# A change to a kernel

A Trainium2 kernel in raw Bass. Each change is traced through the code before it is run; then its result is given, and at the end why.

## The inputs

From the reference program:

~~~python
D_MODEL = 1024
BATCH = 1
SEQ = 512
DEPTH = 2
N_HEADS = 16
N_KV_HEADS = 4
HEAD_DIM = 64
GROUP = N_HEADS // N_KV_HEADS
ATTN_WIDTH = N_HEADS * HEAD_DIM
KV_WIDTH = N_KV_HEADS * HEAD_DIM
WINDOW = 128
BLOCK = 128
ATTN_IN = 2 * ATTN_WIDTH + 2 * KV_WIDTH
POOL_WIDTH = D_MODEL
POOL_WINDOWS = (2, 4, 8, 16)
N_POOL_GROUPS = len(POOL_WINDOWS)
POOL_GC = POOL_WIDTH // N_POOL_GROUPS
POOL_IN = 2 * POOL_WIDTH
N_MIXERS = 2
N_A = (DEPTH + 1) // 2
N_B = DEPTH // 2
EPS = 1e-6
CHUNK = 64
Q_BLOCK = 128
ROPE_THETA = 10000.0
SB_HEAD_DIM = 64
SB_WIDTH = D_MODEL // 2
SB_HEADS = SB_WIDTH // SB_HEAD_DIM
DF_HEAD_DIM = 64
DF_WIDTH = D_MODEL - SB_WIDTH
DF_HEADS = DF_WIDTH // (2 * DF_HEAD_DIM)
MIX_WIDTH = SB_WIDTH + DF_WIDTH
PROJ_WIDTH = 3 * SB_WIDTH + 3 * DF_WIDTH
D_FF = 4 * D_MODEL
_drawn_inputs = setup_inputs
def setup_inputs(seed=0):
    out = dict(first_inputs(seed))
    for name, value in second_inputs(seed + 1).items():
        if name != "x":
            out[name + "_2"] = value
    return out
def setup_inputs(seed=0):
    import zlib
    import numpy as np
    out = dict(_drawn_inputs(seed))
    spreads = {}
    factors = {'attn_sinks': 8.0,
     'attn_norm_2': 4.056,
     'subln_norm_2': 7.766,
     'lam_q2_2': 8.0,
     'mlp_norm_2': 3.682,
     'final_norm_2': 2.845}
    for name, (base, spread) in spreads.items():
        noise = np.random.default_rng([zlib.crc32(name.encode()), seed]).standard_normal(out[name].shape)
        drawn = base * np.exp(spread * noise) if base else spread * noise
        out[name] = __import__('jax').numpy.asarray(drawn.astype(out[name].dtype))
    for name, factor in factors.items():
        out[name] = (out[name] * factor).astype(out[name].dtype)
    return out
~~~

## The kernel

This version passes the check below. Parts that the changes do not touch are left out, as marked.

~~~python
import math
from contextlib import ExitStack
import concourse.bass as bass
from concourse import mybir
F32 = mybir.dt.float32
F32R = mybir.dt.float32r
BF16 = mybir.dt.bfloat16
ALU = mybir.AluOpType
ACT = mybir.ActivationFunctionType
P = 128
EPS = 1e-6
NEG = -1e30
# ... lines 13 to 16 left out
        before = self.n.get(name, 0)
        self.n[name] = before + k
        return before
def make_plan(depth):
    tally = Tally()
# ... lines 22 to 34 left out
        elif k in ("sb_pv", "sb_o", "df_sq"):
# ... lines 36 to 39 left out
    plan = {}
# ... lines 41 to 58 left out
    for l in range(depth):
# ... lines 60 to 76 left out
        for d in range(4):
            first = 4 * (5 + 3 * d)
# ... lines 79 to 82 left out
            out_ = at(first + 14, op="df_pv", d=d)
            at(first + 14, op="df_sq", d=d, of=out_)
            at(first + 18, op="df_f", d=d)
        for p in range(4):
            first = 4 * (18 + 2 * p)
            for i, when in enumerate((0, 2, 5)):
                at(first + when, op="sb_qk", p=p, i=i, last=p == 3 and i == 2)
            for i in range(5):
                at(first + 6 + i, op="sb_t", p=p, i=i)
            out_ = at(first + 11, op="sb_pv", p=p, i=0)
            at(first + 12, op="sb_o", p=p, of=out_)
        order = ["df_f", "df_t", "sb_t", "df_qk", "sb_qk", "df_pv", "sb_pv", "df_sq", "sb_o"]
        for position, step in sorted(todo, key=lambda x: (x[0], order.index(x[1]["op"]))):
            step["part"] = position % 4
# ... lines 97 to 102 stand in the diff
    return plan
def build(nc, x, norm_g, attn_w_in, attn_sinks, attn_w_out, pool_w_in, pool_w_mix, pool_scale,
          pool_w_out, final_g, w_in_2, w_o_2, attn_norm_2, subln_norm_2, lam_q1_2, lam_k1_2,
          lam_q2_2, lam_k2_2, mlp_norm_2, w_ff1_2, w_ff2_2, final_norm_2, rope_table, out):
    S, D = x.shape[1], x.shape[2]
    KT = D // P
    NB = S // P
    DEPTH = w_in_2.shape[0]
    FF = w_ff1_2.shape[2]
    BLOCKS = FF // D
    plan = make_plan(DEPTH)
    LAST_T = plan["tiles"]
    NS = S + NB
# ... lines 116 to 118 left out
    CHUNKS = [(0, 512, [3]), (512, 512, [2, 0]), (1024, 256, [1])]
    ORD = {3: 0, 2: 1, 0: 2, 1: 3}
    POOL_LOW = {0: range(18, 26), 1: range(18, 26)}
    G_NORM, G_FINAL, G_SCALE, G_ATTN, G_MLP, G_LAST, G_SUB = 0, 16, 24, 32, 48, 64, 72
    GROWS = G_SUB + DEPTH
    G_MID = GROWS
    with ExitStack() as ctx:
        def sb(name, shape, dt=F32, c=ctx):
            return c.enter_context(nc.sbuf_tensor(name, shape, dt))
        def sem(name):
# ... lines 129 to 135 stand in the diff
        ident = sb("ident", [P, P])
        mean_w = sb("mean_w", [P, P])
        eps_w = sb("eps_w", [P, P])
        mask_df = sb("mask_df", [P, 512])
        inv_n = sb("inv_n", [P, PAD])
        grow = sb("grow", [GROWS, P])
        gain = sb("gain", [P, GROWS + KT])
        sink = sb("sink", [P, 16])
        lamw = sb("lamw", [P, 64])
        lamd = sb("lamd", [P, 2 * DEPTH])
        lame = sb("lame", [P, 2 * DEPTH])
        neglam = sb("neglam", [P, DEPTH])
        sq = sb("sq", [P, 2, S])
        acc = sb("acc", [P, S])
        rstd, res_rstd, nt = sb("rstd", [P, NS]), sb("res_rstd", [P, NS]), sb("nt", [P, NS])
        small = sb("small", [P, 64])
        tb = sb("tb", [P, 2, S])
        lamv = tb[:, 0, 0:4 * DEPTH * 64].rearrange("p (v n) -> p v n", v=4)
        U = ctx.enter_context(nc.psum_tensor("U", [P, 2, 512], F32))
        Z = ctx.enter_context(nc.psum_tensor("Z", [P, 2048], F32))
        T = ctx.enter_context(nc.psum_tensor("T", [P, 512], F32))
        O = ctx.enter_context(nc.psum_tensor("O", [P, 512], F32))
# ... lines 158 to 162 left out
        v0 = sb("v0", [P, NB, 256], c=a0)
# ... lines 164 to 166 left out
        a0.close()
        a1 = ExitStack()
        pad = sb("pad", [P, 6, PAD + S], c=a1)
        pf = sb("pf", [P, 2, S], c=a1)
        sz = sb("sz", [P, KT, S], c=a1)
# ... lines 172 to 188 stand in the diff
        cs_landed = sem("cs_landed")
        hi_done, lo_done, lo_pool_done = sem("hi_done"), sem("lo_done"), sem("lo_pool_done")
        psum_done, result_taken = sem("psum_done"), sem("result_taken")
        const_f, const_ready = sem("const_f"), sem("const_ready")
        mean_ready = sem("mean_ready")
        gain_done, gain_ready = sem("gain_done"), sem("gain_ready")
        lam_dot, lam_exp = sem("lam_dot"), sem("lam_exp")
        normed_hi_ready, normed_ready = sem("normed_hi_ready"), sem("normed_ready")
        second_hi_ready, second_ready = sem("second_hi_ready"), sem("second_ready")
        xt_ready = sem("xt_ready")
        first_landed, first_hi_done, first_lo_done, xt_copied = (sem(n) for n in ("first_landed", "first_hi_done", "first_lo_done", "xt_copied"))
        sq_ready, acc_done = sem("sq_ready"), sem("acc_done")
        rsqrt_ready, rstd_done = sem("rsqrt_ready"), sem("rstd_done")
        z_done, z_free = sem("z_done"), sem("z_free")
        p0_done, p0_free = sem("p0_done"), sem("p0_free")
        o_done, o_free = sem("o_done"), sem("o_free")
        negm_ready, exp_done, probs_ready = sem("negm_ready"), sem("exp_done"), sem("probs_ready")
        sigmoid_ready, zo_ready = sem("sigmoid_ready"), sem("zo_ready")
        product_ready, pair_ready = sem("product_ready"), sem("pair_ready")
        rope_shifted, rope_done = sem("rope_shifted"), sem("rope_done")
        df_weights_ready, sub_squares_ready = sem("df_weights_ready"), sem("sub_squares_ready")
        sub_ms_ready, sub_rsqrt_ready, df_out_ready = sem("sub_ms_ready"), sem("sub_rsqrt_ready"), sem("df_out_ready")
# ... lines 211 to 216 stand in the diff
        freed, wo_tiles = {}, set()
        for name, part in plan.items():
            if name in ("attn", "pool") or name[0] == "layer":
                for s in part:
                    freed[s["t"]] = s["r"] + s["n"] * (2 if s["kind"][-1] == "v" and s["t"] % 2 == 0 else 1)
                    if s["kind"] == "wo":
                        wo_tiles.add(s["t"])
            elif name[0] == "ff":
                for i in range(16 * BLOCKS):
# ... lines 226 to 230 left out
        MID = 2
# ... lines 232 to 235 left out
        for l in range(DEPTH):
            for w in plan["layer", l]:
                if w["kind"] in ("dfk", "dfq"):
                    rope_of[l, w["kind"], w["j"]] = rope_of_result[w["r"]] = len(rope_of) + 1
        def raw_view(t):
            k = 4 if t in wo_tiles else 8
            n = 4 * 256 // k
# ... lines 243 to 248 stand in the diff
            return [T[:], Z[:, 1536:2048], O[:], Z[:, 0:512], Z[:, 1024:1536], U[:, 0, :], U[:, 1, :], T[:]][m]
        def swa_scores(head, n):
            w = P if n == 0 else 256
            c = P if n == 0 else 256 * (n % 2)
            if n < 2:
                return Z[:, 1024 * head + c:1024 * head + c + w]
            return Z[:, 1024 * head + 512 + c:1024 * head + 512 + c + w]
        def swa_part(head, n):
# ... lines 257 to 259 left out
        pool_tiles = [plan["layer", l][at]["t"] + 2 for l in range(DEPTH) for at in POOL_LOW[l]]
        last_round, second_round = ({(l, st["p"]): st for l in range(DEPTH) for s in plan["layer", l] for st in s["steps"]
# ... lines 262 to 264 left out
        def scores(st, head, n):
            c0 = 1024 * (round_of(st) % 2) + 512 * head + (384 if n == 0 else 0)
            return Z[:, c0:c0 + P * (n + 1)]
        def round_scores(st):
            c0 = 1024 * (round_of(st) % 2)
            return Z[:, c0:c0 + 1024].rearrange("p (h n) -> p h n", h=2)[:, :, 0:CHUNKS[st["i"]][1]]
        def round_weights(st):
            c0, cn, _ = CHUNKS[st["i"]]
# ... lines 273 to 279 left out
        def lo_count(t):
            return t + 1 - sum(u <= t for u in pool_tiles)
        def wait_low(engine, t):
            if t in pool_tiles:
                engine.wait_ge(lo_pool_done, pool_tiles.index(t) + 1)
            else:
                engine.wait_ge(lo_done, lo_count(t))
# ... lines 287 to 290 left out
        def rows(w, c0, n=256):
            return w[:, c0:c0 + n].rearrange("(k p) n -> p k n", p=P)
        def pair_sources():
            w = attn_w_in[0]
            cols = [1024, 1280] + [256 * i for i in range(4)] + [1536 + 256 * i for i in range(4)]
            out_ = [rows(w, c) for c in cols]
# ... lines 297 to 324 left out
        def _(sp):
# ... lines 326 to 329 left out
            def load(p, src, phase, parity):
# ... lines 331 to 336 left out
                dst = raw[:, parity, :].rearrange("p (k n) -> p k n", k=k)
# ... lines 338 to 347 left out
            for l in range(DEPTH):
# ... lines 349 to 351 left out
                with sp.Fori(0, BLOCKS) as b:
                    for i in range(8):
                        if i < 4:
                            src = w_ff1_2[l][:, bass.ds(b * D + 256 * i, 256)].rearrange("(k p) n -> p k n", p=P)
                        else:
                            c = 256 * (i - 4)
                            src = w_ff2_2[l][bass.ds(b * D, D), c:c + 256].rearrange("(k p) n -> p k n", p=P)
# ... lines 359 to 366 left out
        def _(pool):
            g = nc.gpsimd
            def low_part(t):
# ... lines 370 to 372 left out
                src, shape = raw_view(t)
# ... lines 374 to 434 left out
        def _(act):
# ... lines 436 to 442 left out
            def conv(t, loop=None):
                if loop is None:
                    if t >= LAST_T:
                        return
                    act.wait_ge(raw_landed[t // 2 % 2], 16 * (t // 4 + 1))
                    if t >= 4:
                        act.wait_ge(psum_done, freed[t - 4])
                else:
                    act.wait_ge(raw_landed[t // 2 % 2], loop * 64 + 16 * (t // 4 + 1))
                    act.wait_ge(psum_done, loop * 16 + (loop_r[0] + t - 3))
                src, shape = raw_view(t)
                a.activation(w_slot(WH, t, shape), src, ACT.Copy).then_inc(hi_done, 1)
# ... lines 455 to 481 left out
            def prep(row, kt, r, dst=XH, mid=False):
                act.wait_ge(result_taken, r + 1)
                if row is not None:
                    a.activation(dst[:, kt, :], xT[:, kt, :], ACT.Copy, scale=gain[:, row + kt:row + kt + 1]).then_inc(normed_hi_ready, 1)
                for i in range(2 if mid else 1):
                    n = count["sq"]
                    if n >= 2:
                        act.wait_ge(acc_done, n - 1)
                    kw = dict(scale=gain[:, G_FINAL + kt:G_FINAL + kt + 1]) if i else {}
                    a.activation(sq[:, n % 2, :], xT[:, kt, :], ACT.Square, **kw).then_inc(sq_ready, 1)
                    count["sq"] += 1
# ... lines 493 to 686 left out
            for s in plan["pool"]:
# ... lines 688 to 698 left out
                if kind == "mix":
# ... lines 700 to 702 left out
                    for i in range(4):
                        act.wait_ge(result_taken, s["r"] + i + 1)
                        mh(tb[:, i % 2, :], 2 * i + j, XH)
                if kind == "out":
                    prep(G_MID, j, s["r"], dst=MH, mid=True)
            for l in range(DEPTH):
                for at, s in enumerate(plan["layer", l]):
                    t, j = s["t"], s["j"]
                    layer_slot(s, l, plan["layer", l][at - 1] if 1 <= at <= 17 else None)
                    if s["kind"] == "wo" and s["second"]:
                        for i in range(2):
                            prep(G_MLP + 8 * l, 2 * (j - 4) + i, s["r"] + i, dst=MH)
# ... lines 715 to 731 stand in the diff
                ff_block(BLOCKS - 1, last=True)
            stat(plan["last_stat"], S)
            act.wait_ge(rstd_done, 2)
            for m in range(1, 2 * NB, 2):
                n, c = m % NB, 512 * (m // NB)
                act.wait_ge(y_done, m + 1)
                a.activation(yrow[:, n, c:c + 512], y_bank(m), ACT.Copy, scale=rstd[:, S + n:S + n + 1]).then_inc(y_act, 1)
        @block.vector
        def _(dve):
# ... lines 741 to 747 left out
            def conv(t, loop=None):
                if loop is None:
                    if t >= LAST_T:
                        return
                    dve.wait_ge(raw_landed[t // 2 % 2], 16 * (t // 4 + 1))
                    dve.wait_ge(hi_done, t + 1)
                    if t >= 4:
                        dve.wait_ge(psum_done, freed[t - 4])
                else:
                    dve.wait_ge(raw_landed[t // 2 % 2], loop * 64 + 16 * (t // 4 + 1))
                    dve.wait_ge(hi_done, loop * 16 + (t + 1))
                    dve.wait_ge(psum_done, loop * 16 + (loop_r[0] + t - 3))
                src, shape = raw_view(t)
                v.tensor_tensor(w_slot(WL, t, shape), src, w_slot(WH, t, shape).bitcast(F32), ALU.subtract).then_inc(lo_done, 1)
            def prep_lo(row, kt, to=(XH, XL)):
                count["xh"] += 1
                dve.wait_ge(normed_hi_ready, count["xh"])
                v.scalar_tensor_tensor(out=to[1][:, kt, :], in0=xT[:, kt, :], scalar=gain[:, row + kt:row + kt + 1],
                                       in1=to[0][:, kt, :].bitcast(F32), op0=ALU.mult, op1=ALU.subtract).then_inc(normed_ready, 1)
            def stat(st, c0=0):
# ... lines 768 to 770 left out
                c1 = NS if st.get("columns") else S
                y, t = (res_rstd if st.get("res") else rstd)[:, c0:c1], nt[:, c0:c1]
                after(v.scalar_tensor_tensor(out=t, in0=y, scalar=-0.5, in1=y, op0=ALU.mult, op1=ALU.mult))
                v.tensor_tensor(t, t, Z[:, c0:c1], ALU.mult).then_inc(z_free, 1)
                dve.wait_ge(z_free, st["z"] + 1)
# ... lines 776 to 793 left out
            def swa_softmax_a(st):
# ... lines 795 to 798 left out
                for i in range(2):
                    h, b = 2 * j + i, 8 * i
                    for n in range(NB):
                        lo_, hi_ = swa_part(i, n)
# ... lines 803 to 809 left out
            def swa_softmax_b(st):
                j = st["pair"]
                for i in range(2):
# ... lines 813 to 816 left out
                    for n in range(NB):
                        lo_, hi_ = swa_part(i, n)
# ... lines 819 to 821 left out
            def swa_evict(st, i):
                c0, c1 = swa_round(i)
# ... lines 824 to 836 left out
            def df_max(st, l):
# ... lines 838 to 850 left out
                c0, c1 = ((0, 2), (2, 6), (6, 8))[i]
# ... lines 852 to 1046 left out
            def add_x(ps, kt, last, r):
                i = v.tensor_tensor(xT[:, kt, :], xT[:, kt, :], ps, ALU.add)
                i.then_inc(result_taken, 1)
                if last:
                    dve.wait_ge(result_taken, r + 1)
# ... lines 1052 to 1113 left out
            def pooled(j):
# ... lines 1115 to 1118 left out
                src, sh = 2 + j % 2, 2
                while sh < w:
                    dst = 5 if src == 4 else 4
                    after(v.tensor_tensor(pad[:, dst, PAD:], pad[:, src, PAD:], pad[:, src, PAD - sh:PAD + S - sh], ALU.add))
                    src, sh = dst, 2 * sh
# ... lines 1124 to 1130 left out
            for s in plan["pool"]:
# ... lines 1132 to 1143 left out
                ps = result(r)
# ... lines 1145 to 1149 left out
                elif kind == "mix":
                    for i in range(4):
                        if i:
                            ps = result(r + i)
# ... lines 1154 to 1168 left out
            def take(s, i, l):
# ... lines 1170 to 1173 left out
                ps = result(r + i)
                rb = rstd[:, 0:S]
                if kind in ("dfk", "dfq"):
# ... lines 1177 to 1180 left out
                    dve.wait_ge(result_taken, r + 1)
                    v.tensor_tensor(qk[kind][:, j, :], tb[:, 0, :], qk[kind][:, j, :], ALU.add).then_inc(rope_done, 1)
                elif kind == "sbk":
                    v.tensor_tensor(qk[kind][:, j, :], ps, rb, ALU.mult).then_inc(result_taken, 1)
                elif kind == "sbq":
                    v.scalar_tensor_tensor(out=qk[kind][:, j, :], in0=ps, scalar=0.125, in1=rb, op0=ALU.mult, op1=ALU.mult).then_inc(result_taken, 1)
                elif kind in ("dfv", "sbv"):
                    n = 2 * (j % 2) + i
                    c = 256 * (j // 2)
                    v.tensor_scalar(qk[kind][:, n, c:c + 256], ps[:, 0:256], rstd[:, S + n:S + n + 1], None, ALU.mult).then_inc(result_taken, 1)
                elif kind == "wo":
                    if l == 0 and j == 0 and i == 0:
                        dve.wait_ge(xt_ready, KT)
# ... lines 1194 to 1203 left out
            def finish(s, l):
# ... lines 1205 to 1208 left out
                for st in s["steps"]:
                    if st["op"] == "stat":
                        stat(st)
                        if not st.get("res"):
                            v.tensor_tensor(keys[:, 0, :], keys[:, 0, :], rstd[:, 0:S], ALU.mult)
                            for i in range(2):
                                after(v.tensor_tensor(cs[:, i, :], cs[:, i, :], rstd[:, 0:S], ALU.mult))
            for l in range(DEPTH):
# ... lines 1217 to 1219 left out
                    before = plan["layer", l][at - 1] if 1 <= at <= 17 else None
                    layer_slot(s, l, at, before, at not in POOL_LOW[l] and not s.get("second"))
                    if at >= 17:
                        finish(s, l)
                t0, r0 = plan["ff", l]
# ... lines 1225 to 1250 stand in the diff
                ff_block(BLOCKS - 1, last=True)
                count["mh"] += 8 * BLOCKS
                count["usq"] += 8 * BLOCKS
            stat(plan["last_stat"], S)
            dve.wait_ge(rstd_done, 2)
            for m in range(0, 2 * NB, 2):
                n, c = m % NB, 512 * (m // NB)
                dve.wait_ge(y_done, m + 1)
                v.tensor_scalar(yrow[:, n, c:c + 512], y_bank(m), rstd[:, S + n:S + n + 1], None, ALU.mult).then_inc(y_dve, 1)
        @block.tensor
        def _(pe):
            mm = nc.tensor.matmul
            def begin(r, loop=None):
                if r < KT + 2:
                    if r >= KT:
                        pe.wait_ge(result_taken, r - KT + 1)
                    elif r == KT - 1:
                        pe.wait_ge(gain_ready, 1)
                elif loop is None:
                    if r >= 2:
                        pe.wait_ge(result_taken, r - 1)
                else:
                    pe.wait_ge(result_taken, loop * 16 + (r - 1))
                return U[:, r % 2, :]
            def three(o, wh, wl, xh, xl, first, last, **kw):
                mm(o, wl, xh, start=first, stop=False, **kw)
                mm(o, wh, xl, start=False, stop=False, **kw)
                return mm(o, wh, xh, start=False, stop=last, **kw)
            def tile_parts(s, kts=None, ready=None):
                kind, t, r = s["kind"], s["t"], s["r"]
                a, al = operands[s["operand"]]
                def part(i):
# ... lines 1283 to 1288 left out
                    if kind == "wo":
                        res, k0 = r + i // 2, 2 * (i % 2)
                        o = begin(res) if i % 2 == 0 else U[:, res % 2, :]
                        base = 0 if s["second"] else 4
                        for k in range(k0, k0 + 2):
                            if ready and i < 2:
                                pe.wait_ge(second_ready, ready[k])
# ... lines 1296 to 1306 left out
                    elif kind[-1] == "v":
# ... lines 1308 to 1310 left out
                        t2 = t - t % 2
                        s2 = t2 % 4
# ... lines 1313 to 1327 left out
                                pe.wait_ge(ready["sem"], ready[k])
# ... lines 1329 to 1361 left out
            def swa_qk(st):
# ... lines 1363 to 1366 left out
                for n in range(NB):
                    k0 = max(n - 1, 0) * P
# ... lines 1369 to 1372 left out
            def swa_t(st, i):
                c0, c1 = swa_round(i)
# ... lines 1375 to 1397 left out
                    ready = {"sem": normed_ready, **{k: k + 1 for k in range(8)}}
                if kind == "out" and s["j"] == 0:
                    ready = {"sem": second_ready, **{k: k + 1 for k in range(8)}}
# ... lines 1401 to 1419 left out
                    ready = {"sem": normed_ready, **{k: 8 + k + 1 for k in range(8)}}
# ... lines 1421 to 1424 left out
                    ready = {"sem": second_ready, **{c: 16 + n + 1 for n, c in enumerate(kts)}}
# ... lines 1426 to 1454 left out
            def df_turn(st, l):
                d, i = st["d"], st["i"]
                c0, cn, _ = CHUNKS[i]
# ... lines 1458 to 1462 left out
            def sb_turn(st, l):
# ... lines 1464 to 1466 left out
                for k in range(4):
                    if i < 4:
                        head, c0, _ = sb_t_part(i)
# ... lines 1470 to 1485 left out
            def sb_pv(st, l):
# ... lines 1487 to 1489 left out
                pe.wait_ge(result_taken, pair_slot(l, "sbv", 1 + 2 * (p // 2))["r"] + 2)
                pe.wait_ge(o_free, st["o"])
# ... lines 1492 to 1498 left out
            def df_f(st, l):
                pe.wait_ge(df_out_ready, 4 * l + st["d"] + 1)
                pe.wait_ge(p0_free, st["p0"])
# ... lines 1502 to 1504 left out
            m_seen = 24
            for l in range(DEPTH):
                for s in plan["layer", l]:
                    ready = None
                    if s["kind"] == "dfk" and s["j"] == 0:
                        ready = {"sem": normed_ready, **{k: 16 + 16 * l + k + 1 for k in range(8)}}
# ... lines 1511 to 1530 left out
                                sb_pv(st, l)
                        parts[part]()
                    for st in s["steps"]:
                        if st["op"] == "stat":
# ... lines 1535 to 1556 stand in the diff
                m_seen += 8 * BLOCKS
            def y_turn(m):
                half, n = m // NB, m % NB
                for k in range(4):
                    pe.wait_ge(xt_ready, KT + 4 * half + k + 1)
                    i = nc.tensor.transpose(y_bank(m)[:, P * k:P * k + P], xf[:, 4 * half + k, P * n:P * n + P], ident[:])
                i.then_inc(y_done, 1)
# ... lines 1564 to 1569 stand in the diff
            pe.wait_ge(sq_ready, sum(squares))
            for n in range(NB):
                q = slice(P * n, P * n + P)
                mm(Z[:, 512 + n:513 + n], acc[:, q], mean_w[:, 0:1], start=True, stop=False)
                i = mm(Z[:, 512 + n:513 + n], sq[:, (KT - 1) % 2, q], mean_w[:, 0:1], start=False, stop=True)
            i.then_inc(z_done, 1)
            for m in range(NB, 2 * NB):
                if m > NB:
                    pe.wait_ge(result_taken, r0 + 16 * BLOCKS)
                if m == 2 * NB - 1:
# ... lines 1580 to 1604 left out
~~~

## The check

Each version is built for the chip and then run in the instruction-level simulator with its race detector on. The run must end, and the outputs must be finite and agree with the reference within bounds. A version can fail by a data race, a semaphore race, a deadlock, NaN or inf, wrong values, a read of memory that it has not written, or a refusal by the build. The simulator fills memory that was never written with NaN and refuses most reads of bytes that still belong to an earlier tile.

## Change 1, to the kernel above

~~~diff
--- before.py
+++ after.py
@@ -97,6 +97,7 @@
             s[position // 4]["steps"].append(use_in_place(step))
         plan["ff_stat", l] = use(op="stat")
         plan["ff", l] = (tally.take("t", 64), tally.take("r", 64))
+        plan["ff_free", l] = tuple(tally.n[k] for k in ("z", "p0", "o"))
     plan["last_stat"] = use(op="stat", columns=True)
     plan["o"] = tally.n["o"]
     plan["tiles"] = tally.n["t"]
@@ -129,7 +130,11 @@
             return ctx.enter_context(nc.semaphore(name))
         xT = sb("xT", [P, KT, S])
         XH, XL = sb("XH", [P, KT, S], F32R), sb("XL", [P, KT, S], F32R)
-        MH, ML = sb("MH", [P, KT, S], F32R), sb("ML", [P, KT, S], F32R)
+        m0 = ExitStack()
+        MH = sb("MH", [P, KT, S], F32R, c=m0)
+        m0.close()
+        xf = sb("xf", [P, KT, S])
+        ML = sb("ML", [P, KT, S], F32R)
         operands = {"X": (XH, XL), "M": (MH, ML)}
         raw = sb("raw", [P, 2, KT * 256])
         WH, WL = sb("WH", [P, 4, KT * P], F32R), sb("WL", [P, 4, KT * P], F32R)
@@ -172,17 +177,31 @@
         acc_mid = sb("acc_mid", [P, S], c=a1)
         a1.close()
         a2 = ExitStack()
+        resets = sb("resets", [P, S], c=a2)
         keys, queries, values = (sb(n, [P, 4, S], c=a2) for n in ("keys", "queries", "values"))
         qk = {"dfk": keys, "dfq": queries, "dfv": values, "sbk": keys, "sbq": queries, "sbv": values}
         W = sb("W", [P, 4, 1280], c=a2)
         cs = W[:, 3, 0:2 * S].rearrange("p (a n) -> p a n", a=2)
-        resets = sb("resets", [P, S], c=a2)
         pt = sb("pt", [P, 2, 1280], c=a2)
         a2.close()
         a3 = ExitStack()
-        xf = sb("xf", [P, KT, S], c=a3)
-        yrow = sb("yrow", [P, NB, D], c=a3)
+        sb("over_resets", [P, S], c=a3)
+        TH, TL = sb("TH", [P, 4, 768], F32R, c=a3), sb("TL", [P, 4, 768], F32R, c=a3)
+        EH = sb("EH", [P, 2, 1536], F32R, c=a3)
+        sb("over_cs", [P, 1792], c=a3)
+        EL = sb("EL", [P, 2, 1536], F32R, c=a3)
         a3.close()
+        a3 = ExitStack()
+        sb("under_token_sums", [P, 512 + 3072], c=a3)
+        token_raw = sb("token_raw", [P, 4, 768], c=a3)
+        sb("under_weight_sums", [P, 3072], c=a3)
+        fourth_raw = sb("fourth_raw", [P, S], c=a3)
+        sb("under_sums", [P, 1280], c=a3)
+        sums_raw = sb("sums_raw", [P, 2, 1536], c=a3)
+        a3.close()
+        a4 = ExitStack()
+        yrow = sb("yrow", [P, NB, D], c=a4)
+        a4.close()
         in_landed = [sem("in_landed0"), sem("in_landed1")]
         gains_landed, par_landed = sem("gains_landed"), sem("par_landed")
         raw_landed = [sem("raw_landed0"), sem("raw_landed1")]
@@ -211,6 +230,10 @@
         sb_guarded, sb_summed = sem("sb_guarded"), sem("sb_summed")
         softplus_ready, sb_logs_ready, sb_weights_ready = sem("softplus_ready"), sem("sb_logs_ready"), sem("sb_weights_ready")
         relu_squared = sem("relu_squared")
+        token_sums, token_hi, token_lo = sem("token_sums"), sem("token_hi"), sem("token_lo")
+        weight_sums, sums_hi, sums_lo = sem("weight_sums"), sem("sums_hi"), sem("sums_lo")
+        chain_done, chain_copied = sem("chain_done"), sem("chain_copied")
+        fifth_done, half_added = sem("fifth_done"), sem("half_added")
         dve_step, act_step = sem("dve_step"), sem("act_step")
         y_done, y_dve, y_act = sem("y_done"), sem("y_dve"), sem("y_act")
         stored = sem("stored")
@@ -243,6 +266,17 @@
             return raw[:, t // 2 % 2, :].rearrange("p (k n) -> p k n", k=k)[:, :, n * (t % 2):n * (t % 2) + n], k
         def w_slot(w, t, k):
             return w[:, t % 4, :].rearrange("p (k n) -> p k n", k=k)
+        def blocks_of(w, t):
+            return w[:, t % 4:t % 4 + 2, :].rearrange("p a (h n) -> p (a h) n", h=2)
+        def quarters(t):
+            return raw[:, t // 2 % 2, :].rearrange("p (k j i c) -> p j i k c", k=4, j=2, i=2)
+        def corners(t):
+            return raw[:, t // 2 % 2, :].rearrange("p (k y c) -> p y k c", k=4, y=4)[:, 0::3]
+        def four(ap):
+            return ap.rearrange("p (k c) -> p k c", k=4)
+        def strip(q):
+            first = plan["ff", 0][1] % 2
+            return U[:, first, 0:256], U[:, 1 - first, 0:256], Z[:, 1024 * (q % 2):1024 * (q % 2) + 1024], T[:, 0:256]
         def x_bank(kt):
             return [U[:, 0, :], U[:, 1, :], T[:], Z[:, 1536:2048], O[:], Z[:, 512:1024], Z[:, 1024:1536], Z[:, 0:512]][kt]
         def y_bank(m):
@@ -715,17 +749,78 @@
                 t0, r0 = plan["ff", l]
                 loop_r[0] = r0 - t0
                 def ff_block(b, first=False, last=False):
-                    for i in range(16):
-                        if t0 + 16 * (BLOCKS - 1) + i + 2 < LAST_T or not last:
+                    for i in range(8):
+                        if i < 6:
                             conv(t0 + i + 2, b)
+                        elif i == 6:
+                            first_halves_hi(t0 + 8, b, (psum_done, b * 16 + (r0 + 6)))
+                            sums_hi_of(0, b, 0)
+                        else:
+                            sums_hi_of(0, b, 1)
+                            sums_hi_of(0, b, 2)
+                            last_quarter_hi(t0 + 8, b, r0 + 6)
                         if first and i == 0:
                             stat(plan["ff_stat", l])
-                        if i < 8:
-                            act.wait_ge(result_taken, b * 16 + (r0 + i + 1))
-                            a.activation(sq[:, i % 2, :], tb[:, i % 2, :], ACT.Square).then_inc(relu_squared, 1)
-                            a.activation(XH[:, i, :], tb[:, i % 2, :], ACT.Square).then_inc(second_hi_ready, 1)
-                        elif last:
-                            prep(G_ATTN + 8 * (l + 1) if l < DEPTH - 1 else None, i - 8, r0 + 16 * b + i, dst=MH)
+                        kp = i // 2
+                        act.wait_ge(result_taken, b * 16 + (r0 + i + 1))
+                        a.activation(sq[:, i % 2, :], tb[:, i % 2, :], ACT.Square).then_inc(relu_squared, 1)
+                        if i % 2 == 0:
+                            act.wait_ge(token_sums, b * 12 + (w0 + 3 * kp + 1))
+                            a.activation(XH[:, i, :], sq[:, 0, :], ACT.Copy).then_inc(second_hi_ready, 1)
+                        else:
+                            a.activation(XH[:, i, :], tb[:, 1, :], ACT.Square).then_inc(second_hi_ready, 1)
+                            act.wait_ge(token_sums, b * 12 + (w0 + 3 * kp + 3))
+                            a.activation(TH[:, kp, :], token_raw[:, kp, :], ACT.Copy).then_inc(token_hi, 1)
+                    for q in range(4):
+                        t = t0 + 8 + 2 * q
+                        chain_copy(q, b, 0)
+                        if q < 3:
+                            sums_hi_of(q + 1, b, 0)
+                            sums_hi_of(q + 1, b, 1)
+                            first_halves_hi(t + 2, b, (psum_done, b * 16 + (r0 + 8 + 2 * q)))
+                            chain_copy(q, b, 1)
+                            sums_hi_of(q + 1, b, 2)
+                            last_quarter_hi(t + 2, b, r0 + 8 + 2 * q)
+                        else:
+                            if not last or t + 2 < LAST_T:
+                                conv(t + 2, b)
+                            chain_copy(q, b, 1)
+                            if not last or t + 2 < LAST_T:
+                                conv(t + 3, b)
+                        if last and q:
+                            for kt in (2 * q - 2, 2 * q - 1):
+                                prep(G_ATTN + 8 * (l + 1) if l < DEPTH - 1 else None, kt, r0 + 16 * b + 8 + kt, dst=MH)
+                    if last:
+                        for kt in (6, 7):
+                            prep(G_ATTN + 8 * (l + 1) if l < DEPTH - 1 else None, kt, r0 + 16 * b + 8 + kt, dst=MH)
+                def first_halves_hi(t, b, busy):
+                    act.wait_ge(raw_landed[t // 2 % 2], b * 64 + 16 * (t // 4 + 1))
+                    act.wait_ge(*busy)
+                    a.activation(blocks_of(WH, t)[:, 0:2].rearrange("p j (k c) -> p j k c", k=4), quarters(t)[:, :, 0], ACT.Copy).then_inc(hi_done, 1)
+                def last_quarter_hi(t, b, r_busy):
+                    act.wait_ge(raw_landed[t // 2 % 2], b * 64 + 16 * (t // 4 + 1))
+                    act.wait_ge(psum_done, b * 16 + r_busy)
+                    a.activation(four(blocks_of(WH, t)[:, 2]), quarters(t)[:, 1, 1], ACT.Copy).then_inc(hi_done, 1)
+                def sums_hi_of(q, b, i):
+                    t = t0 + 8 + 2 * q
+                    act.wait_ge(weight_sums, b * 12 + (w0 + 3 * q + i + 1))
+                    if i == 0:
+                        dst, src = EH[:, q % 2, 0:1024], sums_raw[:, q % 2, 0:1024]
+                    elif i == 1:
+                        dst, src = EH[:, q % 2, 1024:1536], sums_raw[:, q % 2, 1024:1536]
+                    else:
+                        dst, src = blocks_of(WH, t)[:, 3], fourth_raw[:]
+                    a.activation(dst, src, ACT.Copy).then_inc(sums_hi, 1)
+                def chain_copy(q, b, i):
+                    p1, u, z, _ = strip(q)
+                    act.wait_ge(chain_done, b * 8 + (c0 + 2 * q + i + 1))
+                    if i == 0:
+                        dst, src = u, p1
+                    else:
+                        dst = z.rearrange("p (a h n) -> p a h n", a=2, h=2)[:, :, 1]
+                        src = u.unsqueeze(1).broadcast_to([P, 2, 256])
+                    a.activation(dst, src, ACT.Copy).then_inc(chain_copied, 1)
+                w0, c0, h0 = 12 * BLOCKS * l, 8 * BLOCKS * l, 4 * BLOCKS * l
                 ff_block(0, first=True)
                 with act.Fori(1, BLOCKS - 1) as b:
                     ff_block(b)
@@ -1225,26 +1320,152 @@
                 loop_r[0] = r0 - t0
                 m0 = count["mh"]
                 u0 = count["usq"]
+                w0, h0, k0 = 12 * BLOCKS * l, 4 * BLOCKS * l, 4 * BLOCKS * l
+                def corner_sums(q, b):
+                    t = t0 + 8 + 2 * q
+                    dve.wait_ge(raw_landed[t // 2 % 2], b * 64 + 16 * (t // 4 + 1))
+                    if q >= 2:
+                        dve.wait_ge(psum_done, b * 16 + (r0 + 8 + 2 * q - 2))
+                    shared = quarters(t)[:, 0, 1].unsqueeze(1).broadcast_to([P, 2, 4, P])
+                    out_ = sums_raw[:, q % 2, 0:1024].rearrange("p (j k c) -> p j k c", j=2, k=4)
+                    v.tensor_tensor(out_, corners(t), shared, ALU.subtract).then_inc(weight_sums, 1)
+                def third_sum(q, b):
+                    t = t0 + 8 + 2 * q
+                    dve.wait_ge(weight_sums, b * 12 + (w0 + 3 * q + 1))
+                    v.tensor_tensor(four(sums_raw[:, q % 2, 1024:1536]), four(sums_raw[:, q % 2, 512:1024]), quarters(t)[:, 0, 0],
+                                    ALU.add).then_inc(weight_sums, 1)
+                def fourth_sum(q, b):
+                    t = t0 + 8 + 2 * q
+                    dve.wait_ge(weight_sums, b * 12 + (w0 + 3 * q + 2))
+                    v.tensor_tensor(four(fourth_raw[:]), quarters(t)[:, 1, 0], four(sums_raw[:, q % 2, 1024:1536]),
+                                    ALU.subtract).then_inc(weight_sums, 1)
+                def first_halves_lo(q, b):
+                    t = t0 + 8 + 2 * q
+                    dve.wait_ge(hi_done, b * 16 + (t + 1))
+                    if q == 0:
+                        dve.wait_ge(psum_done, b * 16 + (r0 + 6))
+                    elif q == 1:
+                        dve.wait_ge(psum_done, b * 16 + (r0 + 8))
+                    hi, lo_ = (blocks_of(w, t)[:, 0:2].rearrange("p j (k c) -> p j k c", k=4) for w in (WH, WL))
+                    v.tensor_tensor(lo_, quarters(t)[:, :, 0], hi.bitcast(F32), ALU.subtract).then_inc(lo_done, 1)
+                def sums_lo_of(q, b, i):
+                    t = t0 + 8 + 2 * q
+                    if i == 0:
+                        dve.wait_ge(sums_hi, b * 12 + (w0 + 3 * q + 2))
+                        dve.wait_ge(weight_sums, b * 12 + (w0 + 3 * q + 3))
+                        hi, lo_, src = EH[:, q % 2, :], EL[:, q % 2, :], sums_raw[:, q % 2, :]
+                    else:
+                        dve.wait_ge(sums_hi, b * 12 + (w0 + 3 * q + 3))
+                        hi, lo_, src = blocks_of(WH, t)[:, 3], blocks_of(WL, t)[:, 3], fourth_raw[:]
+                    v.tensor_tensor(lo_, src, hi.bitcast(F32), ALU.subtract).then_inc(sums_lo, 1)
+                def last_quarter_lo(q, b):
+                    t = t0 + 8 + 2 * q
+                    dve.wait_ge(hi_done, b * 16 + (t + 2))
+                    if q >= 2:
+                        dve.wait_ge(psum_done, b * 16 + (r0 + 8 + 2 * q - 2))
+                    hi, lo_ = four(blocks_of(WH, t)[:, 2]), four(blocks_of(WL, t)[:, 2])
+                    v.tensor_tensor(lo_, quarters(t)[:, 1, 1], hi.bitcast(F32), ALU.subtract).then_inc(lo_done, 1)
+                def token_tile(i, b):
+                    kp = i // 2
+                    c0, c1 = slice(0, 256), slice(256, 512)
+                    dve.wait_ge(relu_squared, b * 8 + (u0 + i + 1))
+                    if i % 2 == 0:
+                        v.tensor_tensor(sq[:, 0, c1], sq[:, 0, c0], sq[:, 0, c1], ALU.subtract).then_inc(token_sums, 1)
+                    else:
+                        v.tensor_tensor(token_raw[:, kp, c0], sq[:, 1, c1], sq[:, 0, c1], ALU.subtract).then_inc(token_sums, 1)
+                    dve.wait_ge(second_hi_ready, b * 8 + (m0 + i + 1))
+                    v.tensor_tensor(XL[:, i, :], sq[:, i % 2, :], XH[:, i, :].bitcast(F32), ALU.subtract).then_inc(second_ready, 1)
+                    if i % 2:
+                        dve.wait_ge(token_sums, b * 12 + (w0 + 3 * kp + 2))
+                        v.tensor_tensor(token_raw[:, kp, c1], sq[:, 1, c0], token_raw[:, kp, c0], ALU.subtract)
+                        v.scalar_tensor_tensor(out=token_raw[:, kp, 512:768], in0=token_raw[:, kp, c0], scalar=-1.0, in1=sq[:, 0, c0],
+                                               op0=ALU.mult, op1=ALU.subtract).then_inc(token_sums, 1)
+                def token_low(kp, b):
+                    dve.wait_ge(token_hi, b * 4 + (k0 + kp + 1))
+                    v.tensor_tensor(TL[:, kp, :], token_raw[:, kp, :], TH[:, kp, :].bitcast(F32), ALU.subtract).then_inc(token_lo, 1)
+                def add_first(q, b):
+                    dve.wait_ge(chain_done, b * 8 + (2 * h0 + 2 * q + 1))
+                    p1, _, _, _ = strip(q)
+                    v.tensor_tensor(xT[:, 2 * q, 0:256], xT[:, 2 * q, 0:256], p1, ALU.add).then_inc(half_added, 1)
+                def add_right(q, b):
+                    _, _, _, e = strip(q)
+                    dve.wait_ge(fifth_done, b * 4 + (h0 + q + 1))
+                    right = xT[:, 2 * q:2 * q + 2, 256:512]
+                    v.tensor_tensor(right, right, e.unsqueeze(1).broadcast_to([P, 2, 256]), ALU.add).then_inc(half_added, 1)
+                def add_lower(q, b):
+                    dve.wait_ge(psum_done, b * 16 + (r0 + 8 + 2 * q + 2))
+                    _, _, z, _ = strip(q)
+                    v.tensor_tensor(xT[:, 2 * q + 1, 0:256], xT[:, 2 * q + 1, 0:256], z[:, 256:512], ALU.add).then_inc(half_added, 1)
+                def add_tops(q, b):
+                    _, _, z, _ = strip(q)
+                    dve.wait_ge(half_added, b * 12 + (w0 + 3 * q + 2))
+                    v.tensor_tensor(xT[:, 2 * q, :], xT[:, 2 * q, :], z[:, 512:1024], ALU.add).then_inc(result_taken, 1)
+                def add_bottoms(q, b):
+                    _, _, z, _ = strip(q)
+                    dve.wait_ge(half_added, b * 12 + (w0 + 3 * q + 3))
+                    v.tensor_tensor(xT[:, 2 * q + 1, :], xT[:, 2 * q + 1, :], z[:, 0:512], ALU.add).then_inc(result_taken, 1)
+                def after_layer(kt, b):
+                    dve.wait_ge(result_taken, r0 + 16 * b + 8 + kt + 1)
+                    if l < DEPTH - 1:
+                        prep_lo(G_ATTN + 8 * (l + 1), kt, (MH, ML))
+                    else:
+                        v.tensor_scalar(xf[:, kt, :], xT[:, kt, :], gain[:, G_LAST + kt:G_LAST + kt + 1], None, ALU.mult).then_inc(xt_ready, 1)
                 def ff_block(b, first=False, last=False):
-                    for i in range(16):
-                        if t0 + 16 * (BLOCKS - 1) + i + 2 < LAST_T or not last:
+                    for i in range(8):
+                        if i < 6:
                             conv(t0 + i + 2, b)
+                        elif i == 6:
+                            first_halves_lo(0, b)
+                            fourth_sum(0, b)
+                        else:
+                            sums_lo_of(0, b, 0)
                         if first and i == 0:
                             stat(plan["ff_stat", l])
+                        if i in (2, 4, 6):
+                            token_low(i // 2 - 1, b)
                         ps = result(r0 + i, b)
-                        if i < 8:
-                            v.scalar_tensor_tensor(out=tb[:, i % 2, :], in0=ps, scalar=0.0, in1=rstd[:, 0:S], op0=ALU.max,
-                                                   op1=ALU.mult).then_inc(result_taken, 1)
-                            dve.wait_ge(relu_squared, b * 8 + (u0 + i + 1))
-                            dve.wait_ge(second_hi_ready, b * 8 + (m0 + i + 1))
-                            v.tensor_tensor(XL[:, i, :], sq[:, i % 2, :], XH[:, i, :].bitcast(F32), ALU.subtract).then_inc(second_ready, 1)
-                        else:
-                            kt = i - 8
-                            add_x(ps, kt, last, r0 + 16 * b + i if last else None)
-                            if last and l < DEPTH - 1:
-                                prep_lo(G_ATTN + 8 * (l + 1), kt, (MH, ML))
-                            elif last:
-                                v.tensor_scalar(xf[:, kt, :], xT[:, kt, :], gain[:, G_LAST + kt:G_LAST + kt + 1], None, ALU.mult).then_inc(xt_ready, 1)
+                        v.scalar_tensor_tensor(out=tb[:, i % 2, :], in0=ps, scalar=0.0, in1=rstd[:, 0:S], op0=ALU.max,
+                                               op1=ALU.mult).then_inc(result_taken, 1)
+                        if i == 5:
+                            corner_sums(0, b)
+                        token_tile(i, b)
+                        if i == 5:
+                            third_sum(0, b)
+                    sums_lo_of(0, b, 1)
+                    token_low(3, b)
+                    last_quarter_lo(0, b)
+                    for q in range(4):
+                        t = t0 + 8 + 2 * q
+                        if q < 3:
+                            corner_sums(q + 1, b)
+                        if q:
+                            add_lower(q - 1, b)
+                            add_tops(q - 1, b)
+                        if q < 3:
+                            third_sum(q + 1, b)
+                            fourth_sum(q + 1, b)
+                            sums_lo_of(q + 1, b, 0)
+                            first_halves_lo(q + 1, b)
+                        add_first(q, b)
+                        if q:
+                            add_bottoms(q - 1, b)
+                        if q < 3:
+                            sums_lo_of(q + 1, b, 1)
+                            last_quarter_lo(q + 1, b)
+                        elif not last or t + 2 < LAST_T:
+                            conv(t + 2, b)
+                            conv(t + 3, b)
+                        add_right(q, b)
+                        if last and q:
+                            after_layer(2 * q - 2, b)
+                            after_layer(2 * q - 1, b)
+                    add_lower(3, b)
+                    add_tops(3, b)
+                    if last:
+                        after_layer(6, b)
+                    add_bottoms(3, b)
+                    if last:
+                        after_layer(7, b)
                 ff_block(0, first=True)
                 with dve.Fori(1, BLOCKS - 1) as b:
                     ff_block(b)
@@ -1535,22 +1756,91 @@
                             stat(st)
                 m_seen += 8
                 t0, r0 = plan["ff", l]
+                w0, c0, k0 = 12 * BLOCKS * l, 8 * BLOCKS * l, 4 * BLOCKS * l
+                z_free_, p0_free_, o_free_ = plan["ff_free", l]
+                def product(out_, w, x, kps, first, last, wide=None):
+                    for kp in kps:
+                        c = slice(P * kp, P * kp + P)
+                        hi, lo_ = w[0][:, c], w[1][:, c]
+                        opens = first and kp == 0
+                        if opens and wide:
+                            mm(wide[0], lo_, wide[1], start=True, stop=False)
+                        else:
+                            mm(out_, lo_, x[0](kp), start=opens, stop=False)
+                        mm(out_, hi, x[1](kp), start=False, stop=False)
+                        i = mm(out_, hi, x[0](kp), start=False, stop=last and kp == 3)
+                    return i
+                def tokens(x, k, c0):
+                    return tuple(lambda kp, m=m: m[:, k(kp), c0:c0 + 256] for m in x)
+                def ff_pair(q, b, first=False):
+                    t, r = t0 + 8 + 2 * q, r0 + 8 + 2 * q
+                    p1, u, z, e = strip(q)
+                    a11, a12, a22, s4 = ((blocks_of(WH, t)[:, n], blocks_of(WL, t)[:, n]) for n in range(4))
+                    s3, s1, s2 = ((EH[:, q % 2, 512 * n:512 * n + 512], EL[:, q % 2, 512 * n:512 * n + 512]) for n in range(3))
+                    even, odd, same = (lambda kp: 2 * kp), (lambda kp: 2 * kp + 1), (lambda kp: kp)
+                    b11, t1 = tokens((XH, XL), even, 0), tokens((XH, XL), even, 256)
+                    b21, b22 = tokens((XH, XL), odd, 0), tokens((XH, XL), odd, 256)
+                    t2, t4, t3 = (tokens((TH, TL), same, 256 * n) for n in range(3))
+                    every = range(4)
+                    def copied(i):
+                        pe.wait_ge(chain_copied, b * 8 + (c0 + 2 * q + i + 1))
+                    pe.wait_ge(lo_done, b * 16 + lo_count(t))
+                    if first and q == 0:
+                        pe.wait_ge(z_free, z_free_)
+                        pe.wait_ge(p0_free, p0_free_)
+                        pe.wait_ge(o_free, o_free_)
+                    if q >= 2:
+                        pe.wait_ge(result_taken, b * 16 + (r - 2))
+                    else:
+                        pe.wait_ge(result_taken, b * 16 + (r0 + 7))
+                    if q:
+                        pe.wait_ge(half_added, b * 12 + (w0 + 3 * q - 1))
+                    for kp in every:
+                        if q == 0:
+                            pe.wait_ge(second_ready, b * 8 + (m_seen + 2 * kp + 1))
+                        product(p1, a11, b11, [kp], True, True)
+                    if q == 0:
+                        pe.wait_ge(result_taken, b * 16 + (r0 + 8))
+                    mm(u, a11[0][:, 0:P], b11[0](0), start=True, stop=False).then_inc(chain_done, 1)
+                    if q == 0:
+                        pe.wait_ge(second_ready, b * 8 + (m_seen + 8))
+                    product(z[:, 512:768], a12, b21, every, True, False, wide=(z[:, 512:1024], XH[:, 1, :]))
+                    if q == 0:
+                        pe.wait_ge(sums_lo, b * 8 + (c0 + 2 * q + 1))
+                        product(e, s1, t1, [0, 1], True, True)
+                    pe.wait_ge(lo_done, b * 16 + lo_count(t + 1))
+                    for kp in every:
+                        if q == 0:
+                            pe.wait_ge(token_lo, b * 4 + (k0 + kp + 1))
+                        product(z[:, 0:256], a22, t4, [kp], True, False, wide=(z[:, 0:512], TH[:, 0, 256:768]))
+                    if q:
+                        pe.wait_ge(sums_lo, b * 8 + (c0 + 2 * q + 1))
+                    copied(0)
+                    product(u, s2, t2, every, False, True).then_inc(chain_done, 1)
+                    product(e, s1, t1, every if q else [2, 3], True, True).then_inc(fifth_done, 1)
+                    copied(1)
+                    product(z[:, 256:512], s3, t3, every, False, True)
+                    pe.wait_ge(sums_lo, b * 8 + (c0 + 2 * q + 2))
+                    product(z[:, 768:1024], s4, b22, every, False, True).then_inc(psum_done, 2)
                 def ff_block(b, first=False):
-                    for i in range(16):
+                    for i in range(8):
                         t, r = t0 + i, r0 + i
                         pe.wait_ge(lo_done, b * 16 + lo_count(t))
-                        o = begin(r, b)
+                        if first or i >= 2:
+                            o = begin(r, b)
+                        else:
+                            pe.wait_ge(half_added, b * 12 + (w0 - 1))
+                            o = U[:, r % 2, :]
                         for k in range(KT):
                             if first and i == 0:
                                 pe.wait_ge(normed_ready, 24 + 16 * l + k + 1)
-                            if i == 8:
-                                pe.wait_ge(second_ready, b * 8 + (m_seen + k + 1))
-                            h_, l_ = (MH, ML) if i < 8 else (XH, XL)
                             c = slice(P * k, P * k + P)
-                            last = three(o, WH[:, t % 4, c], WL[:, t % 4, c], h_[:, k, :], l_[:, k, :], k == 0, k == KT - 1)
+                            last = three(o, WH[:, t % 4, c], WL[:, t % 4, c], MH[:, k, :], ML[:, k, :], k == 0, k == KT - 1)
                         last.then_inc(psum_done, 1)
                         if first and i == 0:
                             stat(plan["ff_stat", l])
+                    for q in range(4):
+                        ff_pair(q, b, first)
                 ff_block(0, first=True)
                 with pe.Fori(1, BLOCKS) as b:
                     ff_block(b)
@@ -1564,6 +1854,7 @@
             st = plan["last_stat"]
             pe.wait_ge(z_free, st["z"])
             pe.wait_ge(o_free, plan["o"])
+            pe.wait_ge(result_taken, r0 + 16 * BLOCKS - 2)
             for m in range(NB):
                 y_turn(m)
             pe.wait_ge(acc_done, sum(sums))
~~~

### Trace

1. Hunks, in order.
   - `make_plan`: `ff_free`, the z/p0/o tallies after the ff stat.
   - SBUF: `xf` takes `MH`'s place, `resets` moves to the head of a2, and TH/TL/EH/EL, `token_raw`, `fourth_raw`, `sums_raw` and `yrow` overlay a2.
   - Ten new semaphores are declared.
   - Views: `strip(q)` gives p1 = U[first], u = U[1-first], z = one 1024-column half of Z, e = T[:,0:256].
   - ACT: 8 up-projection turns, then 4 pairs with `chain_copy` writing PSUM.
   - DVE: weight and token sums, low parts, five adds per pair.
   - PE: `ff_pair` replaces results 8..15 of a block.
   - Tail: `pe.wait_ge(result_taken, r0 + 16 * BLOCKS - 2)` before `y_turn`.

2. Arithmetic. `corners` takes y = 0 and 3, so s3 = a11-a21 and s1 = a22-a21. `third_sum` gives s2 = s1+a11, and `fourth_sum` gives s4 = a12-s2. For tokens, t1 = b11-b12, t2 = b22-t1, t4 = b21-t2, t3 = -t2-b11 = -b22-b12. With u = a11·b11 + s2·t2:
   - top right: s1·t1 + u + s4·b22 reduces to a11·b12 + a12·b22;
   - bottom right: s1·t1 + u + s3·t3 reduces to a21·b12 + a22·b22;
   - bottom left: u + s3·t3 + a22·t4 reduces to a21·b11 + a22·b21.

   The top left is direct. The adds put each term where it belongs: `add_right` puts e in both rows, and `add_lower` puts u+s3·t3 on the lower left. The formula holds.

3. PSUM seeding. Does the accumulation keep data written by ACT? The Trainium skill's PSUM page says engine writes leave the written-bits alone and a matmul without the first flag adds where the bit is set. For u, the dummy `mm(u, ..., start=True, stop=False)` sets the bits of 256 columns, ACT copies p1 over it, and `product(u, s2, t2, every, False, True)` adds after `copied(0)`. For z, the two `wide` openings cover 512 columns each, ACT then overwrites columns 256:512 and 768:1024, and s3·t3 and s4·b22 come after `copied(1)`. Starts fall in separate banks. Closed.

4. SBUF overlay, in floats from the start of a2: resets 0–512, keys 512, queries 2560, values 4608, W 6656, cs 10496–11520, pt 11776–14336. The new layout has TH 512–3584, TL 3584–6656, EH 6656–9728, EL 11520–14592. `token_raw` starts at 512+3072 = 3584, exactly TL. `fourth_raw` is 9728–10240. `sums_raw` starts at 3584+3072+3072+512+1280 = 11520, exactly EL. cs and resets are spared for the next layer. In-place lows are elementwise and follow `token_hi` or `sums_hi`. `sums_lo_of(q,b,0)` also waits for `weight_sums` 3q+3, the last reader of the third sum.

5. Space. Printed bytes: xT, XH, XL, MH, ML, raw, WH, WL 131072. Constants from ident to neglam come to about 4848 (PAD taken as 16; its line is left out). sq, acc, the three rstd buffers, small and tb come to 16688. Together that is 152608. Of the printed members the a-region goes from 57344 to 58368, giving 210976 against about 208 KiB. About 2 KB remains, but lines 158 to 162 are left out, so this rests on the printed part only.

6. Does `xf` overwrite `MH` too early? `after_layer(0)` in the last block runs after pair results, which follow every up-projection matmul on PE. `prep(None, ...)` writes no MH there. Closed.

7. Reuse inside the loop. Pair q waits `half_added` w0+3q-1. The DVE order is first, right, lower for each q, so 3q-1 is `add_right(q-1)`, and p1 and T are free. `result_taken` at r-2 = r0+6+2q is both rows of pair q-2, so that half of Z is free. For q = 0, r0+7 frees U[first] and r0+8 frees the other bank. In a later block, turns 0 and 1 wait `half_added` w0-1+12b, which is `add_right(3)` of the block before (12b-1). Turn 2's `begin` waits r0+16b+1, which follows `add_bottoms(3)` on DVE. EL reuse: `corner_sums(q)` for q ≥ 2 waits psum_done r0+6+2q, the end of pair q-2. `strip` uses layer 0's parity. The plan lines are left out; the printed kinds suggest an even count per layer.

8. p1 readers. `chain_copy(q,b,0)` on ACT and `add_first` on DVE both wait for the same `chain_done` value (2·h0 = 8·BLOCKS·l = c0), and nothing orders the two reads of U[first]. The PSUM page counts two engines reading one bank × quadrant together as a collision. Whether the simulator flags read against read is not printed, so this is a possible fault only.

9. Tail, with BLOCKS = 4. `result_taken` is r0 at the ff start and r0+64 at the end. In the last block, 48+8 turns give r0+56, pairs 0, 1, 2 bring it to r0+62, `add_tops(3)` gives r0+63 and `add_bottoms(3)` r0+64. The new wait is r0+62, met by `add_bottoms(2)`. DVE then still has to run `add_right(3)`, `after_layer(4)`, `after_layer(5)`, `add_lower(3)`, `add_tops(3)` and `add_bottoms(3)`.

10. What do `y_turn(0)` and `y_turn(1)` write? `y_bank` is `[T[:], Z[:, 1536:2048], O[:], Z[:, 0:512], ...]`. For q = 3, e is T[:,0:256] and z is Z[:,1024:2048], so z[:,512:1024] is Z[:,1536:2048]. Thus `y_turn(0)` overwrites what `add_right(3)` reads, and `y_turn(1)` overwrites what `add_tops(3)` reads.

11. Could another wait order them? `y_turn` waits `xt_ready` up to KT+4, given by `after_layer(3)` in the q = 2 trip, before both reads. `z_free` and `o_free` concern older stats and attention rounds. Pair 3's waits reach `half_added` 8 (`add_right(2)`), and `copied` values come from ACT. The wait for `r0 + 16 * BLOCKS` stands only in the later loop, at m > NB. So nothing orders them.

12. Timing agrees. `add_lower(3)` waits for `psum_done` from pair 3's last matmul, and `add_tops(3)` follows it. PE can go straight from that matmul to four transposes into T and then into Z[:,1536:2048], while DVE still has the 256-column add. Correction to the wording of step 9: `add_right(3)` may well run in time, since `fifth_done` precedes two products, but only by timing. The Z pair overlaps or comes close on ordinary schedules.

13. Ranking. The unordered PE write of Z[:,1536:2048] against the DVE read in `add_tops(3)`, with T against `add_right(3)` beside it, follows from printed lines on every schedule. The p1 double read is second. The arithmetic, overlay and loop waits hold. A race report at the tail is the forecast, with wrong values its consequence if it went unreported.

Verdict before the run: it fails with a data race (chance of passing: 8 in 100).

### Result

The version failed with a data race.

~~~text
PsumBankConflict: PSUM bank conflict (core 0): Activation READ(U) and the earlier DVE READ(U) both use PSUM bank 0, partitions 0-31, and nothing orders them: the earlier instruction is DVE instruction #921 and engine Activation is only synchronized with DVE instructions through #918.
Prior Instruction I-5063 : DVE TensorTensor wait:S[chain_done]>=7 out=[dt.float32@xT_set+3072:[[4096, 128], [1, 256]]] in=[dt.float32@xT_set+3072:[[4096, 128], [1, 256]], dt.float32@U_set:[[1024, 128], [1, 256]]] op=AluOpType.add  update:S[half_added]++1
Current Instruction I-1852 : ACT Activation wait:S[chain_done]>=7 out=[dt.float32@U_set+512:[[1024, 128], [1, 256]]] in=[dt.float32@U_set:[[1024, 128], [1, 256]], 0, 1, 0] func=ActivationFunctionType.Copy  update:S[chain_copied]++1
~~~

## Trying a fix

Step 8 found it: at q = 3, `add_first` (I-5063) and `chain_copy` (I-1852) read U bank 0 behind the same `chain_done>=7`. `add_first` must wait for `chain_copied`; the reverse wait would deadlock at q = 0. Steps 9 to 12's tail wait needs r0+63, `add_tops(3)`.

~~~diff
--- before.py
+++ after.py
@@ -1385,5 +1385,5 @@
                     v.tensor_tensor(TL[:, kp, :], token_raw[:, kp, :], TH[:, kp, :].bitcast(F32), ALU.subtract).then_inc(token_lo, 1)
                 def add_first(q, b):
-                    dve.wait_ge(chain_done, b * 8 + (2 * h0 + 2 * q + 1))
+                    dve.wait_ge(chain_copied, b * 8 + (2 * h0 + 2 * q + 1))
                     p1, _, _, _ = strip(q)
                     v.tensor_tensor(xT[:, 2 * q, 0:256], xT[:, 2 * q, 0:256], p1, ALU.add).then_inc(half_added, 1)
@@ -1855,5 +1855,5 @@
             pe.wait_ge(z_free, st["z"])
             pe.wait_ge(o_free, plan["o"])
-            pe.wait_ge(result_taken, r0 + 16 * BLOCKS - 2)
+            pe.wait_ge(result_taken, r0 + 16 * BLOCKS - 1)
             for m in range(NB):
                 y_turn(m)
~~~

`chain_copied` at 2q+1 follows ACT's read of p1, and ACT reaches that copy without needing `add_first(q)`, so no cycle appears. At r0+63 `add_right(3)` and `add_tops(3)` are done, which frees T and Z[:,1536:2048]; Z[:,1024:1536] waits behind the last squares. No space changes. What remains is a hidden fault in left-out lines, such as raw reload gates, or a numeric bound. A pass is more likely than not. Chance of passing: 77 in 100.

The patched version deadlocked.

~~~text
DeadlockException: Deadlock detected!
simulate(): machine quiescent with 40 timeline(s) still parked — deadlock:
  core 0 I-14716: parked on DeviceAcquire { device: Engine { engine: PE, component: WAIT_STAGE }, role: OTHER, parts: DeviceParts { mask: 65535, mode: 0 } }
  core 0 I-14716: parked on SemWait { wait: SyncWait { sync_type: semaphore, id: 165, ant_name: Some("chain_copied"), wait_mode: sem_ge_reg, wait_value: None, wait_reg: Some("PE_tmp_14713") }, receive_overhead_ns: 29 }
  core 0 I-14717: parked on DeviceAcquire { device: Engine { engine: PE, component: WAIT_STAGE }, role: OTHER, parts: DeviceParts { mask: 65535, mode: 0 } }
  core 0 I-14718: parked on DeviceAcquire { device: Engine { engine: PE, component: WAIT_STAGE }, role: OTHER, parts: DeviceParts { mask: 65535, mode: 0 } }
[cut]
~~~

### A second try, on top of the first

The bank conflict is gone; a fault it hid shows. The message, cut, has PE parked on `chain_copied` with a register wait, so in its `Fori` over blocks 1 to BLOCKS - 1. In the last block, pair 3 has t = t0+14. The replaced guard tested `t0 + 16 * (BLOCKS - 1) + i + 2 < LAST_T`; change 1 tests `t + 2 < LAST_T`, or t0+16, without the blocks' 48. In the last layer LAST_T is likely t0+64, so the test passes. ACT then calls `conv(t + 2, b)` for tile t0+64 and waits for a `raw_landed` that no load brings, before `chain_copy(3, b, 1)`; PE stays at `copied(1)`. The trace missed it. A repair must restore the term in both ACT guards and in DVE's equal one.

~~~diff
--- before.py
+++ after.py
@@ -783,8 +783,8 @@
                             last_quarter_hi(t + 2, b, r0 + 8 + 2 * q)
                         else:
-                            if not last or t + 2 < LAST_T:
+                            if not last or t + 16 * (BLOCKS - 1) + 2 < LAST_T:
                                 conv(t + 2, b)
                             chain_copy(q, b, 1)
-                            if not last or t + 2 < LAST_T:
+                            if not last or t + 16 * (BLOCKS - 1) + 2 < LAST_T:
                                 conv(t + 3, b)
                         if last and q:
@@ -1453,5 +1453,5 @@
                             sums_lo_of(q + 1, b, 1)
                             last_quarter_lo(q + 1, b)
-                        elif not last or t + 2 < LAST_T:
+                        elif not last or t + 16 * (BLOCKS - 1) + 2 < LAST_T:
                             conv(t + 2, b)
                             conv(t + 3, b)
~~~

In the last layer both engines now skip tiles t0+64 and t0+65; in the layer before, the test still holds and the next layer's first tiles are converted. ACT reaches `chain_copy(3, b, 1)`, PE leaves `copied(1)`, and DVE finishes the adds. The tail runs for the first time with its wait at r0+63, so a race there, or an output outside its bound, is the remaining risk. A pass is likely. Chance of passing: 84 in 100.

The patched version passed the check.

The pass confirms that the three patched faults leave no report; it does not prove the tail hunk, which no run tested alone. The patch cures the bank conflict and the deadlock, though not run on a chip. For q < 3 the `chain_copied` wait adds no order. The patch gives up two overlaps: the p1 reads at q = 3, and the first tail transposes with `add_right(3)` and `add_tops(3)`. The first try expected any remaining fault in left-out lines or in a numeric bound; it stood in the printed guards. That no load brings tile t0+64 rests on left-out lines, and the printed part of the second message shows no wait of ACT; the pass agrees with both.

## Why change 1 failed

Two engines on one PSUM bank and partitions must be ordered, reads included, by the simulator's message. For q < 3, `sums_lo_of(q + 1, b, 0)` stands before `add_first` and waits for `sums_hi` at w0+3q+5, which in-order ACT raises after `chain_copy(q, b, 0)`; at q = 3 that branch is skipped. Before the change, DVE alone took these results through `add_x`.

A chip can be harmed: the Trainium skill's PSUM page measured overlapping ScalarE and VectorE reads of one bank and quadrant as `PSUM_COLLISION`, mostly with wrong data. One increment releases both reads, so they can overlap (not run).

Second rule: a bound on a tile index must count the blocks already passed.

The trace in hindsight. The forecast of a data race was reached by the wrong leading cause: step 13 put the tail first. Step 8 had the reported pair but called it "a possible fault only", although the PSUM page that it cited measures read against read.

Step 8 is also false in "nothing orders the two reads": only q = 3 is open. Its equality 2·h0 = c0 recounts correctly.

The tail overwrite of steps 10 to 12 recounts as unordered, but no run reported it. The patched version lacks it.

Step 13 is false in "loop waits hold" and "on every schedule", and steps 9 and 12 miss the same fault, the guard `t + 2 < LAST_T`. The second run's deadlock and the pass after the guard was mended bear this out: ACT and PE would stop in the last layer's last block, ahead of the tail.

Step 5 rested on left-out lines, step 7's parity on a guess.

To carry over. When a change lets two engines access one PSUM bank in the same partitions, reads included, find the wait or chain of waits that orders one access behind the other in every trip, especially the last, where a skipped branch may remove the wait that ordered the earlier trips. Recount in that last trip every guard that the change rewrote, too.
